# A change to a kernel

A Trainium2 kernel in Tile. Each change is traced through the code before it is run; then its result is given, and at the end why.

## The inputs

From the reference program:

~~~python
D_MODEL = 1024
BATCH = 1
SEQ = 256
DEPTH = 1
DEC_BATCH = 1
DEC_SEQ = 1024
PAST_LEN = 128
N_GROUPS = 4
D_POOL = D_MODEL
D_CONV = D_MODEL
D_FNET = D_MODEL
G_POOL = D_POOL // N_GROUPS
G_FNET = D_FNET // N_GROUPS
POOL_WINDOWS = (2, 4, 8, 16)
CONV_WIDTH = 31
CONV_PAD = CONV_WIDTH // 2
D_FF = 4 * D_MODEL
D_PLE = 256
N_BRANCH = 3
D_IN = D_POOL + 2 * D_CONV + D_FNET + N_BRANCH * D_MODEL
SPLITS = (D_POOL, D_POOL + 2 * D_CONV, D_POOL + 2 * D_CONV + D_FNET)
EPS = 1e-6
kernel_name = "hybrid_pool_conv_fourier_encoder"
_first_inputs = setup_inputs
_narrow_inputs = setup_inputs
~~~

The reference program's inputs, by name, type and shape:

~~~text
x_prompt: float32 [1, 256, 1024]
x_sample: float32 [1, 1024, 1024]
p_prompt: float32 [1, 1, 256, 256]
p_sample: float32 [1, 1, 1024, 256]
norm_mix_g: float32 [1, 1024]
w_in: float32 [1, 1024, 7168]
b_gate: float32 [1, 3072]
pool_w: float32 [1, 4, 256, 256]
pool_scale: float32 [1, 1024]
conv_w: float32 [1, 31, 1024]
conv_b: float32 [1, 1024]
conv_ln_g: float32 [1, 1024]
conv_ln_b: float32 [1, 1024]
conv_out_w: float32 [1, 1024, 1024]
fnet_w: float32 [1, 4, 256, 256]
w_o: float32 [1, 1024, 1024]
norm_ff_g: float32 [1, 1024]
w_ff1: float32 [1, 1024, 4096]
w_ff2: float32 [1, 4096, 1024]
norm_ple_g: float32 [1, 1024]
w_ple_gate: float32 [1, 1024, 1024]
w_ple_proj: float32 [1, 256, 1024]
final_norm_g: float32 [1024]
~~~

## The kernel

This version passes the check below. Parts that the changes do not touch are left out, as marked.

~~~python
from collections import deque
import numpy as np
import concourse.bass as bass
import concourse.tile as tile
from concourse import mybir
F32 = mybir.dt.float32
F32R = mybir.dt.float32r
AF = mybir.ActivationFunctionType
ALU = mybir.AluOpType
P = 128
KT = 8
S = 1024
R = 256
T = S + R
SLOT = 1288
WIDE = 1328
GAP = 15
TAPS = 31
CW = S + GAP + R
NB = ((0, 512), (512, 512), (1024, 256))
EW, OW = 642, 638
EPS = 1e-6
V_GMIX, V_GFF, V_GPLE, V_GFIN, V_BG, V_PS, V_CB, V_LG, V_LB, V_CWT = 0, 8, 16, 24, 32, 56, 64, 72, 80, 88
NV = V_CWT + KT * TAPS
NEDGE = 4 * 40
NCONST = NV + P + 10 + 1 + NEDGE
class Weights:
    def __init__(self, nc, pool, units):
        self.nc, self.pool, self.units = nc, pool, units
        self.raw, self.split = {}, {}
        self.loaded = self.prepared = self.at = 0
    def load(self, upto):
        while self.loaded < min(upto, len(self.units)):
            i = self.loaded
            if self.units[i][1] is not None:
                self.raw[i] = self.pool.tile([P, 1024], F32, tag="wr", bufs=2, name=f"wr{i}")
                self.nc.sync.dma_start(out=self.raw[i], in_=self.units[i][1])
            self.loaded += 1
    def load_into(self, tiles):
        for t in tiles:
            self.nc.sync.dma_start(out=t[:, :1024], in_=self.units[self.loaded][1])
            self.raw[self.loaded] = t[:, :1024]
            self.loaded += 1
    def operands(self):
        i = self.prepared
        self.prepared += 1
        self.split[i] = tuple(self.pool.tile([P, 1024], F32R, tag=t, bufs=3, name=f"{t}{i}") for t in ("wh", "wl"))
        return self.split[i]
    def prepare(self, upto):
        nc = self.nc
        while self.prepared < min(upto, len(self.units)):
            i = self.prepared
            self.load(i + 1)
            raw = self.raw.pop(i)
            eng = self.units[i][0]
            hi, lo = self.operands()
            if eng in "dq":
                nc.vector.tensor_copy(out=hi, in_=raw)
            else:
                nc.scalar.activation(out=hi, in_=raw, func=AF.Copy)
            (nc.gpsimd if eng in "pq" else nc.vector).tensor_tensor(
                out=lo, in0=raw, in1=hi[:, :].bitcast(F32), op=ALU.subtract)
    def next(self, ahead=2, loads=3):
        i = self.at
        self.at += 1
        self.prepare(i + 1 + ahead)
        self.load(i + loads + ahead)
        return self.split.pop(i)
def trunk_tile(tc, nc, a):
    from contextlib import ExitStack
    with ExitStack() as ctx:
        _trunk(ctx, tc, nc, a)
def _trunk(ctx, tc, nc, a):
    cp = ctx.enter_context(tc.tile_pool(name="const", bufs=1))
    wp = ctx.enter_context(tc.tile_pool(name="wts", bufs=2))
    bp = ctx.enter_context(tc.tile_pool(name="big", bufs=1))
    dp = ctx.enter_context(tc.tile_pool(name="spill", bufs=1, space=bass.MemoryType.DRAM))
    pm = ctx.enter_context(tc.tile_pool(name="pm", bufs=2, space=bass.MemoryType.PSUM))
    pq = ctx.enter_context(tc.tile_pool(name="pq", bufs=2, space=bass.MemoryType.PSUM))
    ctx.enter_context(tc.manual_schedule(engines={mybir.EngineType.SP}))
    dve, act, pe, pool, sp = nc.vector, nc.scalar, nc.tensor, nc.gpsimd, nc.sync
    BUFS = dict(R=16, F=8, v=2, c=2, q=2, s=3)
    count = [0]
    def slot(tag, dt=F32, name="x"):
        count[0] += 1
        cols = WIDE if tag in "vc" else SLOT
        return bp.tile([P, cols], dt, tag=tag, bufs=BUFS[tag], name=f"{name}{count[0]}")
    def spill(cols, name):
        count[0] += 1
        return dp.tile([P, cols], F32, tag=f"{name}{count[0]}", name=f"d_{name}{count[0]}")
    def mm_psum():
        count[0] += 1
        return pm.tile([P, 1536], F32, tag="mm", name=f"mm{count[0]}")
    def sm_psum():
        count[0] += 1
        return pq.tile([P, 512], F32, tag="sm", name=f"sm{count[0]}")
    def f32(ap):
        return ap.bitcast(F32)
    cst = cp.tile([P, NCONST], F32, name="cst")
    o = NV
    ident = cst[:, o:o + P]
    o += P
    mhalf = cst[:, o:o + 10]
    o += 10
    ones_col = cst[:, o:o + 1]
    o += 1
    edge = cst[:, o:o + NEDGE]
    mean_col = cp.tile([P, 1], F32, name="mean_col")
    dve.memset(mean_col, 1.0 / 1024.0)
    def vec(base, i):
        return cst[:, base + i:base + i + 1]
    bg = deque()
    def pump(budget):
        while bg and budget > 0:
            try:
                budget -= next(bg[0])
            except StopIteration:
                bg.popleft()
    def drain():
        pump(1e9)
    def passes(ps, w, x, wc, xo, blocks, first, last):
        (wh, wl), (xh, xl) = w, x
        for n, (ww, xx) in enumerate(((wh, xh), (wh, xl), (wl, xh))):
            for po, xb, size in blocks:
                ins = pe.matmul(ps[:, po:po + size], ww[:, wc:wc + P], xx[:, xo + xb:xo + xb + size],
                                start=first and n == 0, stop=last and n == 2)
        return ins
    TB = tuple((b, b, n) for b, n in NB)
    def mtile(ps, w, xs, wcs, blocks=TB, xo=0, first=True, last=True):
        for j, (x, wc) in enumerate(zip(xs, wcs)):
            passes(ps, w, x, wc, xo, blocks, first and j == 0, last and j == len(xs) - 1)
    def split(src, tag, name, cols=T, lo_tag=None, eng=dve):
        hi = slot(tag, dt=F32R, name=name + "h")
        lo = slot(lo_tag or tag, dt=F32R, name=name + "l")
        act.activation(out=hi[:, :cols], in_=src[:, :cols], func=AF.Copy)
        eng.tensor_tensor(out=lo[:, :cols], in0=src[:, :cols], in1=f32(hi[:, :cols]), op=ALU.subtract)
        return hi, lo
    def token_rsqrt(ss, lo=0, hi=T):
        n = (hi - lo) // P
        pc = sm_psum()
        for j in range(n):
            pe.matmul(pc[:, j:j + 1], ss[:, lo + j * P:lo + (j + 1) * P], ones_col, start=True, stop=True)
        count[0] += 1
        c = cp.tile([P, 10], F32, tag="cmp", bufs=2, name=f"cmp{count[0]}")
        r = cp.tile([P, 10], F32, tag="cmr", bufs=2, name=f"cmr{count[0]}")
        dve.tensor_scalar(out=c[:, :n], in0=pc[:, :n], scalar1=1.0 / 1024.0, scalar2=EPS,
                          op0=ALU.mult, op1=ALU.add)
        pool.tensor_tensor(out=r[:, :n], in0=c[:, :n], in1=mhalf[:, :n], op=ALU.pow)
        return r
    def token_rows(r, dst, lo=0, hi=T, by_dma=True):
        n = (hi - lo) // P
        if by_dma:
            ps = sm_psum()
            pe.matmul(ps[:n, :P], r[:, :n], ident, start=True, stop=True)
            count[0] += 1
            rt = cp.tile([10, P], F32, tag="cmt", bufs=1, name=f"cmt{count[0]}")
            act.activation(out=rt[:n, :], in_=ps[:n, :P], func=AF.Copy)
            d = dp.tile([1, T], F32, tag=f"rt{count[0]}", name=f"d_rt{count[0]}")
            sp.dma_start(out=d[:, lo:hi].rearrange("o (j p) -> (o j) p", p=P), in_=rt[:n, :])
            sp.dma_start(out=dst[:, lo:hi], in_=d[:, lo:hi].to_broadcast([P, hi - lo]))
            return
        for j0 in range(0, n, 4):
            ps = sm_psum()
            m = min(4, n - j0)
            for j in range(m):
                pe.matmul(ps[:, j * P:(j + 1) * P], r[:, j0 + j:j0 + j + 1].to_broadcast([P, P]), ident,
                          start=True, stop=True)
            act.activation(out=dst[:, lo + j0 * P:lo + (j0 + m) * P], in_=ps[:, :m * P], func=AF.Copy)
    def token_stat(ss, dst, by_dma=True):
        token_rows(token_rsqrt(ss), dst, by_dma=by_dma)
    def stat_steps(ss, dst, k0, k1):
        r = []
        return {k0: lambda: r.append(token_rsqrt(ss)), k1: lambda: token_rows(r[0], dst)}
    w_in = a["w_in"]
    folded = [spill(1024, "wf") for _ in range(8)]
    pool_in = [spill(2048, "wp") for _ in range(3)]
    w_fold = a["w_fold"]
    units = [("d", a["w_proj"][0]), ("d", a["w_proj"][1]), ("d", a["w_fnet"][0]), ("d", w_fold[0]), ("d", w_fold[1])]
    units += [("d", a["w_fnet"][1])] + [("p", w_fold[i]) for i in range(2, 6)] + [("q", w_fold[6]), ("q", w_fold[7])] + [(None, None)] * 2
    units += [("p", pool_in[g][:, n * 1024:(n + 1) * 1024]) for g in (2, 1, 0) for n in (1, 0)]
    units += [("a", w_in[24]), ("a", w_in[25])]
    units += [("a", folded[g]) for g in range(4)]
    units += [("a", a["w_sp"])]
    units += [("a", folded[4 + g]) for g in range(4)]
    for i in range(8):
        units += [("p", w_in[8 + i]), ("p", w_in[i])]
        if i < 7:
            units += [("p", w_in[26 + 2 * i]), ("p", w_in[27 + 2 * i])]
    units += [("p", w_in[40 + i]) for i in range(8)]
    units += [("d", a["w_conv"][i]) for i in range(8)]
    units += [("d", a["w_o"][i]) for i in range(8)]
    for j in range(8):
        units += [("d", a["w_ff1"][4 * j + i]) for i in range(4)]
        units += [("d", a["w_ff2"][4 * j + i]) for i in range(4)]
    units += [("q", a["w_gate"][i]) for i in range(8)] + [("p", a["w_gate"][i]) for i in range(5)]
    def row_tile(name):
        count[0] += 1
        return cp.tile([P, T], F32, tag="rb", bufs=1, name=f"{name}_{count[0]}")
    W = Weights(nc, wp, units)
    K8 = [k * P for k in range(KT)]
    def pool_raw(b, tag):
        t = slot(tag, name="wpr")
        sp.dma_start(out=t[:, :1024], in_=a["w_pool"][b])
        return t
    pt = []
    for k in range(2):
        t = slot("q", name="pT")
        sp.dma_start(out=t[:, :T], in_=a["pT"][k])
        pt.append(t)
        W.load(k + 1)
    F = []
    for k in range(KT):
        t = slot("F", name="xT")
        sp.dma_start(out=t[:, :T], in_=a["xT"][k])
        F.append(t)
    sp.dma_start(out=cst, in_=a["cst"])
    wpr = pool_raw(0, "s")
    W.load(4)
    rb = row_tile("rb")
    proj_d = spill(8 * T, "proj")
    ph, mw_t, mw_d, X = [], [], [], []
    ss = slot("c", name="ss")
    def square(k):
        if k == 0:
            act.activation(out=ss[:, :T], in_=F[k][:, :T], func=AF.Square)
        else:
            sq = slot("v", name="sq")
            if k == 1:
                pool.tensor_tensor(out=sq[:, :T], in0=F[k][:, :T], in1=F[k][:, :T], op=ALU.mult)
            else:
                act.activation(out=sq[:, :T], in_=F[k][:, :T], func=AF.Square)
            dve.tensor_tensor(out=ss[:, :T], in0=ss[:, :T], in1=sq[:, :T], op=ALU.add)
    def proj(ps, w, i, k):
        passes(ps, w, ph[k], k * 512 + (i % 4) * P, 0, TB, k == 0, k == 1)
    prj = {}
    def proj_out(i, ps):
        st = slot("R" if i < 5 else "s", name="prj")
        act.activation(out=st[:, :T], in_=ps[:, :T], func=AF.Copy)
        prj[i] = st
        if i not in (2, 3, 4):
            proj_spill(i)
    def proj_spill(i):
        sp.dma_start(out=proj_d[:, i * T:(i + 1) * T], in_=prj.pop(i)[:, :T])
    def channel_map(g, w, pm_, ps_):
        b = (g % 2) * 512
        for h in range(2):
            for k in range(2):
                co = h * 256 + k * P
                for n, (cw, ww) in enumerate(((co, w[0]), (co, w[1]), (co + 512, w[0]))):
                    pe.matmul(pm_[:, h * 256:(h + 1) * 256], ct[:, cw:cw + P], ww[:, b + k * 256:b + (k + 1) * 256],
                              start=k == 0 and n == 0, stop=k == 1 and n == 2)
        for k in range(2):
            for n in range(2):
                pe.matmul(ps_, ct[:, 1027 - g:1027 - g + P], w[n][:, b + k * 256:b + (k + 1) * 256],
                          start=k == 0 and n == 0, stop=k == 1 and n == 1)
        return pm_, ps_
    def channel_map_out(g, pm_, ps_):
        t = slot("cv"[g % 2], dt=F32R, name="mw")
        for src, h, l, n in ((pm_[:, :512], t[:, :512], t[:, 512:1024], 512),
                             (ps_[:4], mid[0][:4, g * 256:(g + 1) * 256], mid[1][:4, g * 256:(g + 1) * 256], 256)):
            act.activation(out=h, in_=src, func=AF.Copy)
            dve.tensor_tensor(out=l, in0=src, in1=f32(h), op=ALU.subtract)
        mw_t.append(t)
    def xn_scale(k):
        dve.scalar_tensor_tensor(out=F[k][:, :T], in0=F[k][:, :T], scalar=vec(V_GMIX, k), in1=rb,
                                 op0=ALU.mult, op1=ALU.mult)
    def pool_split(raw, eng):
        hi, lo = slot("R", dt=F32R, name="wph"), slot("R", dt=F32R, name="wpl")
        if eng is dve:
            dve.tensor_copy(out=hi[:, :1024], in_=raw[:, :1024])
        else:
            act.activation(out=hi[:, :1024], in_=raw[:, :1024], func=AF.Copy)
        eng.tensor_tensor(out=lo[:, :1024], in0=raw[:, :1024], in1=f32(hi[:, :1024]), op=ALU.subtract)
        return hi, lo
    first_u = []
    def fold_step(g, h, eng=act):
        w, m = W.next(0, 1), wp[g // 2]
        ps = mm_psum()
        b = (g % 2) * 512
        for k in range(4):
            for c in range(2):
                for n, (x, y) in enumerate(((0, 0), (0, 1), (1, 0))):
                    pe.matmul(ps[:, k * 256:(k + 1) * 256], w[x][:, c * 512 + k * P:c * 512 + (k + 1) * P],
                              m[y][:, b + c * 256:b + (c + 1) * 256], start=c == 0 and n == 0, stop=c == 1 and n == 2)
        src = ps[:, :1024].rearrange("p (k n j) -> p n k j", n=2, k=4)
        cols = slice(h * 512, (h + 1) * 512)
        if g == 3:
            if h == 0:
                first_u.extend((W.operands(), W.operands()))
            parts = [(src[:, 1 - n], *(t[:, cols].rearrange("p (k j) -> p k j", k=4) for t in first_u[n]))
                     for n in range(2)]
            for x, hi, lo in parts:
                act.activation(out=hi, in_=x, func=AF.Copy)
            for x, hi, lo in parts:
                dve.tensor_tensor(out=lo, in0=x, in1=f32(hi), op=ALU.subtract)
            return
        st = slot("s", name="wf")
        out = st[:, :1024].rearrange("p (n k j) -> p n k j", n=2, k=4)
        if eng is dve:
            dve.tensor_copy(out=out, in_=src)
        else:
            act.activation(out=out, in_=src, func=AF.Copy)
        sp.dma_start(out=pool_in[g].rearrange("p (n x) -> p n x", n=2)[:, :, cols],
                     in_=st[:, :1024].rearrange("p (n x) -> p n x", n=2))
    def map_step(g, w):
        return g, *channel_map(g, w, sm_psum(), sm_psum()[:, :256])
    xnh = []
    def xn_hi(k):
        hi = slot("R", dt=F32R, name="xnh")
        xnh.append(hi)
        return act.activation(out=hi[:, :T], in_=F[k][:, :T], func=AF.Copy)
    def xn_lo(k, eng=dve):
        lo = slot("R", dt=F32R, name="xnl")
        ins = eng.tensor_tensor(out=lo[:, :T], in0=F[k][:, :T], in1=f32(xnh[k][:, :T]), op=ALU.subtract)
        X.append((xnh[k], lo))
        return ins
    E = mybir.EngineType
    with tc.manual_schedule(engines={E.PE, E.DVE, E.Activation, E.Pool}):
        for k in range(2):
            hi, lo = slot("R", dt=F32R, name="ph"), slot("R", dt=F32R, name="pl")
            act.activation(out=hi[:, :T], in_=pt[k][:, :T], func=AF.Copy)
            if k == 0:
                W.prepare(1)
            dve.tensor_tensor(out=lo[:, :T], in0=pt[k][:, :T], in1=f32(hi[:, :T]), op=ALU.subtract)
            ph.append((hi, lo))
        W.prepare(2)
        w = W.next(0, 1)
        pss = [mm_psum(), mm_psum()]
        for k in range(2):
            (wh, wl), (xh, xl) = w, ph[k]
            three = (wh, xh), (wl, xh), (wh, xl)
            for j, n in ((j, n) for j in range(3) for n in range(2)) if k == 0 else (
                    (j, n) for n in range(2) for j in range(3)):
                    ww, xx = three[j]
                    wc = k * 512 + n * P
                    for po, xb, size in TB:
                        pe.matmul(pss[n][:, po:po + size], ww[:, wc:wc + P], xx[:, xb:xb + size],
                                  start=k == 0 and j == 0, stop=k == 1 and j == 2)
        square(0)
        square(1)
        proj_out(0, pss[0])
        square(2)
        ct = slot("R", dt=F32R, name="ct")
        pool.dma_start(out=ct[:, :1156], in_=a["dft"][5][:, :1156])
        proj_out(1, pss[1])
        square(3)
        W.load_into([slot("R", name="wr") for _ in range(2)])
        def proj_tile(i):
            ps = mm_psum()
            proj(ps, w, i, 0)
            proj(ps, w, i, 1)
            return ps
        proj_out(2, proj_tile(2))
        square(4)
        square(5)
        proj_out(3, proj_tile(3))
        w = W.next(0, 0)
        ps = proj_tile(4)
        square(6)
        square(7)
        proj_out(4, ps)
        W.prepare(3)
        W.load(7)
        wp = [pool_split(wpr, dve)]
        wpr = pool_raw(1, "v")
        W.prepare(4)
        W.load(8)
        ps = proj_tile(5)
        r = token_rsqrt(ss)
        proj_out(5, ps)
        proj_out(6, proj_tile(6))
        ps = mm_psum()
        proj(ps, w, 7, 0)
        token_rows(r, rb)
        proj(ps, w, 7, 1)
        proj_out(7, ps)
        W.prepare(5)
        W.load_into([slot("R", name="wr") for _ in range(2)])
        mid = [slot("q", dt=F32R, name="mid") for _ in range(2)]
        wf = W.next(0, 1)
        channel_map_out(*map_step(0, wf))
        fold_step(0, 0)
        mp = map_step(1, wf)
        W.prepare(7)
        channel_map_out(*mp)
        W.load(11)
        fold_step(0, 1)
        W.prepare(8)
        W.load(12)
        wp.append(pool_split(wpr, dve))
        xn_scale(0)
        wf = W.next(0, 1)
        channel_map_out(*map_step(2, wf))
        xn_hi(0)
        xn_lo(0)
        fold_step(1, 0, dve)
        xn_scale(1)
        mp = map_step(3, wf)
        W.prepare(10)
        channel_map_out(*mp)
        xn_hi(1)
        fold_step(1, 1)
        W.prepare(11)
        xn_lo(1)
        fold_step(2, 0)
        W.prepare(12)
        xn_scale(2)
        xn_scale(3)
        fold_step(2, 1)
        for k in (2, 3, 4):
            proj_spill(k)
        W.load(16)
        xn_hi(2)
        fold_step(3, 0)
        xn_hi(3)
        xn_lo(2)
        fold_step(3, 1)
        xn_scale(4)
        xn_lo(3)
        xn_hi(4)
        W.prepare(15)
        xn_scale(5)
        xn_lo(4)
        xn_hi(5)
        xn_scale(6)
        xn_lo(5, pool)
        xn_hi(6)
        xn_lo(6)
        xn_scale(7)
        last = xn_hi(7), xn_lo(7)
        for t in mw_t:
            mw_d.append(spill(1024, "mw"))
            sp.dma_start(out=mw_d[-1], in_=f32(t[:, :1024]))
        wu = [W.next(0, 3), W.next(0, 3)]
        pss_u = [mm_psum(), mm_psum()]
        for k in range(10):
            for n in range(2):
                j = k - 2 * n
                if 0 <= j < KT:
                    passes(pss_u[n], wu[n], X[j], K8[j], 0, TB, j == 0, j == KT - 1)
    msp_d = dp.tile([12, 1024], F32, tag="msp", name="d_msp")
    for n, t in enumerate((mid[0], mid[1], mid[0])):
        act.dma_start(out=msp_d[4 * n:4 * n + 4, :], in_=f32(t[:4, :1024]))
    def fold(k):
        x = F[k]
        t = slot("s", name="fold")
        act.activation(out=t[:, 0:513:512], in_=x[:, 0:513:512], func=AF.Copy)
        dve.tensor_tensor(out=t[:, 1:512], in0=x[:, 1:512], in1=x[:, 1023:512:-1], op=ALU.add)
        yield .62
        dve.tensor_tensor(out=t[:, 513:1024], in0=x[:, 1:512], in1=x[:, 1023:512:-1], op=ALU.subtract)
        yield .62
        dve.tensor_tensor(out=x[:, 513:640], in0=x[:, 1025:1152], in1=x[:, 1279:1152:-1], op=ALU.add)
        dve.tensor_tensor(out=x[:, 642:769], in0=x[:, 1025:1152], in1=x[:, 1279:1152:-1], op=ALU.subtract)
        act.activation(out=x[:, 512:642:129], in_=x[:, 1024:1153:128], func=AF.Copy)
# ... lines 455 to 466 left out
        s, lo, hi = u, 0, 1304
        bufs = [slot("c", name="w1"), slot("c", name="w2")]
# ... lines 469 to 488 left out
    def pair(xs, blocks=TB, between=()):
        between = dict(between)
        ws = [W.next(), W.next(1)]
        pss = [mm_psum(), mm_psum()]
        for k in range(len(xs) + 2):
            for n in range(2):
                j = k - 2 * n
                if 0 <= j < len(xs):
                    ins = passes(pss[n], ws[n], xs[j], K8[j], 0, blocks, j == 0, j == len(xs) - 1)
            if k in between:
                with tc.issue_after(ins.ins):
                    between[k]()
        return pss
    inside = {}
    def single():
        w = W.next()
        ps = mm_psum()
        for j in range(KT):
            ins = passes(ps, w, X[j], K8[j], 0, TB, j == 0, j == KT - 1)
            if j in inside:
                with tc.issue_after(ins.ins):
                    inside.pop(j)()
        return ps
    def up_evac(i, ps):
        u = slot("v", name="up")
        for c0, c1 in ((0, 8), (1032, 1040), (1296, 1304)):
            pool.memset(u[:, c0:c1], 0.0)
        act.activation(out=u[:, 8:1032], in_=ps[:, :S], func=AF.Copy)
        act.activation(out=u[:, 1040:1296], in_=ps[:, S:T], func=AF.Copy)
        return u
    gate_d = []
    def gate(i):
        ps = single()
        st = slot("s", name="gt")
        act.activation(out=st[:, :T], in_=ps[:, :T], func=AF.Sigmoid, bias=vec(V_BG, i))
        d = spill(T, "gate")
        act.dma_start(out=d, in_=st[:, :T])
        gate_d.append(d)
    Z = []
    def zsplit(k):
        Z.append(split(F[k], "svcqFFFF"[k], "z", lo_tag="svcqFFFs"[k]))
        yield 1.4
    def fold_weights(g):
        p, m = slot("s", name="wf"), slot("s", name="wf")
        act.dma_start(out=p[:, :1024], in_=w_in[16 + 2 * g])
        act.dma_start(out=m[:, :1024], in_=w_in[17 + 2 * g])
        t = row_tile("wf")
        dve.tensor_tensor(out=t[:, :1024], in0=p[:, :1024], in1=m[:, :1024], op=ALU.add)
        yield 1.14
        dve.tensor_tensor(out=m[:, :1024], in0=p[:, :1024], in1=m[:, :1024], op=ALU.subtract)
        act.dma_start(out=folded[g], in_=t[:, :1024])
        act.dma_start(out=folded[4 + g], in_=m[:, :1024])
        yield 1.14
    fold_q = [fold(k) for k in range(KT)]
    for i, ps in enumerate(pss_u):
        bg.append(pooled(7 - i, up_evac(i, ps)))
        bg.append(fold_q.pop(0))
    with tc.issue_after(last[0].ins), tc.issue_after(last[1].ins):
        pump(12)
    for i in range(2, 8):
# ... lines 549 to 552 left out
        if i < 6:
            bg.append(fold_weights(i - 2))
        with tc.issue_after(last[0].ins), tc.issue_after(last[1].ins):
            pump(13)
    bg.extend(zsplit(k) for k in range(KT - 1))
# ... lines 558 to 562 left out
    EB = ((0, 0, 322), (512, 322, 320))
    OB = ((0, 0, 320), (512, 320, 318))
    u_d = {}
    def u_evac(key, ps, blocks, cols):
# ... lines 567 to 571 left out
        if key == ("e", "sp"):
            d = dp.tile([12, EW], F32, tag="usp", name="d_usp")
            for r, c0 in enumerate((0, 0, cols)):
                act.dma_start(out=d[4 * r:4 * r + 4, :], in_=f32(st[:4, c0:c0 + cols]))
        else:
# ... lines 577 to 579 left out
    for g in (0, 1, 2, 3, "sp"):
        w = W.next()
        ps = mm_psum()
        mtile(ps, w, Z, K8, EB)
        u_evac(("e", g), ps, EB, EW)
    for g in range(4):
        w = W.next()
        ps = mm_psum()
        mtile(ps, w, Z, K8, OB, xo=EW)
        u_evac(("o", g), ps, OB, OW)
    C = [None] * 8
# ... lines 591 to 617 left out
    SW, waiting, free = [], deque(), []
    def swish_splits():
        while free and waiting:
            SW.append(split(C[waiting.popleft()], "R", "sw"))
            yield 1.4
    def layernorm():
        t = lsum[0]
        mu = slot("v", name="mu")
        def mean():
            for b, n in NB:
                ps = sm_psum()
                pe.matmul(ps[:, :n], mean_col.to_broadcast([P, P]), t[:, b:b + n], start=True, stop=True)
                act.activation(out=mu[:, b:b + n], in_=ps[:, :n], func=AF.Copy)
        inside[6] = mean
        yield 1e9
        ss = slot("v", name="lss")
        for i in range(8):
            c = C[i]
            dve.tensor_tensor(out=c[:, :T], in0=c[:, :T], in1=mu[:, :T], op=ALU.subtract)
            yield 1.4
            if i == 0:
                act.activation(out=ss[:, :T], in_=c[:, :T], func=AF.Square)
            else:
                sq = slot("c", name="lsq")
                act.activation(out=sq[:, :T], in_=c[:, :T], func=AF.Square)
                dve.tensor_tensor(out=ss[:, :T], in0=ss[:, :T], in1=sq[:, :T], op=ALU.add)
                yield 1.4
        rb = row_tile("rb")
        inside.update(stat_steps(ss, rb, 2, 6))
        yield 1e9
        yield 1e9
# ... lines 649 to 676 left out
    for i in range(16, 24):
        gate(i)
        if i == 23:
            free.append(True)
            bg.appendleft(swish_splits())
        pump(13.5)
    drain()
    def reload(d, tag="s", name="rl", cols=T, dt=F32):
        t = slot(tag, dt=dt, name=name)
        (pool if dt == F32R else sp).dma_start(out=t[:, :cols], in_=d)
        return t
    X = SW
    M = [None] * 8
    D = [None] * 6
    def dft_load(i, tag):
        D[i] = slot(tag, dt=F32R, name="dft")
        pool.dma_start(out=D[i], in_=a["dft"][i])
    def contribute(m, gt, product):
        if M[m] is None:
            M[m] = slot("F", name="m")
            product(M[m])
        else:
            product(gt)
            dve.tensor_tensor(out=M[m][:, :T], in0=M[m][:, :T], in1=gt[:, :T], op=ALU.add)
    def conv_out(m, ps, gt):
        contribute(m, gt, lambda d: dve.tensor_tensor(
            out=d[:, :T], in0=ps[:, :T], in1=gt[:, :T], op=ALU.mult))
    def pool_out(m, r, gt):
        contribute(m, gt, lambda d: dve.scalar_tensor_tensor(
            out=d[:, :T], in0=r[:, :T], scalar=vec(V_PS, m), in1=gt[:, :T], op0=ALU.mult, op1=ALU.mult))
    MW, UP = {}, {}
    def m_load(g):
        t = MW[g] = slot("v", dt=F32R, name="mw")
        pool.dma_start(out=t[:, :1024], in_=mw_d[g])
        pool.dma_start(out=t[:12, 1024:1280], in_=msp_d[:, g * 256:(g + 1) * 256])
    def u_load(g):
        UP[g] = (reload(u_d[("e", g)], "c", "ue", 2 * EW, F32R), reload(u_d[("o", g)], "c", "uo", 2 * OW, F32R))
    def usp_load():
        nonlocal usp
        usp = slot("R", dt=F32R, name="usp")
        pool.dma_start(out=usp[:12, :EW], in_=u_d[("e", "sp")])
    usp = None
    PAIRS = ((("e", 0), ("e", 128)), (("e", 256), ("e", 384)), (("e", 512), ("e", 514)),
             (("o", 127), ("o", 254)), (("o", 382), ("o", 510)), (("o", 0),))
    evac = []
    def channel_dft(g, loc):
        ue, uo = UP.pop(g)
        mw = MW.pop(g)
        pt_ = []
        for j, pair in enumerate(PAIRS):
            ps = sm_psum()
            if j < 5:
                pt_.append(slot("R", dt=F32R, name="pp"))
            for q, (par, c0) in enumerate(pair):
                out = ps[:, q * 256:(q + 1) * 256]
                u, width, mo = (ue, EW, 0) if par == "e" else (uo, OW, 256)
                for z, (uu, mm) in enumerate(((0, mo), (0, 512 + mo), (width, mo))):
                    pe.matmul(out, u[:, uu + c0:uu + c0 + P], mw[:, mm:mm + 256],
                              start=z == 0, stop=par == "o" and z == 2)
                if par == "e":
                    pe.matmul(out, usp[:12, c0:c0 + P], mw[:12, 1024:1280], start=False, stop=True)
                if j < 5:
                    loc[(par, c0)] = ((pt_[j], q * 256), (pt_[j], 512 + q * 256))
                else:
                    loc[(par, c0)] = ((pt_[0], 1024), (pt_[1], 1024))
            n = 256 * len(pair)
            (th, oh), (tl, ol) = loc[pair[0]]
            act.activation(out=th[:, oh:oh + n], in_=ps[:, :n], func=AF.Copy)
# ... lines 745 to 748 left out
    def gate_add(keep=0):
        while len(gated) > keep:
            m, y, gt = gated.pop(0)
            if m > 4:
                dve.tensor_tensor(out=y[:, :T], in0=y[:, :T], in1=gt[:, :T], op=ALU.mult)
            dve.tensor_tensor(out=M[m][:, :T], in0=M[m][:, :T], in1=y[:, :T], op=ALU.add)
    def position_dft(g, loc):
        for ct in range(2):
            m = 2 * g + ct
            gt = reload(gate_d[16 + m])
            ps = mm_psum()
            def tab(i, o0, n):
                return D[i][:, o0:o0 + n], D[i + 1][:, o0:o0 + n]
            def terms(out, *ts):
                for j, (key, (hi, lo)) in enumerate(ts):
                    (th, oh), (tl, ol) = loc[key]
                    seq = [(th, oh, hi), (tl, ol, hi)]
                    if lo is not None:
                        seq.append((th, oh, lo))
                    for n, (t, off, c) in enumerate(seq):
                        pe.matmul(out, t[:, off + ct * P:off + (ct + 1) * P], c,
                                  start=j == 0 and n == 0, stop=j == len(ts) - 1 and n == len(seq) - 1)
            terms(ps[:, 0:258], (("e", 0), tab(0, 0, 258)), (("e", 128), tab(0, 258, 258)),
                  (("e", 514), (D[0][:, 516:774], None)))
# ... lines 773 to 794 left out
            yield
    steps = [("conv", 0), ("conv", 1)] + [("pool", 0), ("pool", 1)]
    steps += [s for m in range(2, 5) for s in (("conv", m), ("pool", 2 * m - 2), ("pool", 2 * m - 1))]
    steps += [("conv", m) for m in range(5, 8)]
    def step_load(kind, m):
        if kind == "conv":
            return reload(gate_d[8 + m], "s", "gt")
        return reload(pooled_d[m], "vc"[m % 2], "pl"), reload(gate_d[m], "q", "gt")
    loc = [{} for _ in range(4)]
    ahead = deque(step_load(*s) for s in steps[:2])
    for n, (kind, m) in enumerate(steps):
        if n + 2 < len(steps):
            ahead.append(step_load(*steps[n + 2]))
        now = ahead.popleft()
        if kind == "pool":
# ... lines 810 to 815 left out
        if m == 7:
            first = channel_dft(0, loc[0])
            inside.update({0: lambda: (usp_load(), dft_load(0, "R")),
                           1: lambda: (dft_load(1, "R"), dft_load(2, "R")),
                           2: lambda: (dft_load(3, "R"), dft_load(4, "R"))})
            inside.update({k: lambda: next(first) for k in range(3, KT)})
        if m == 0:
            pss = pair(X)
        conv_out(m, pss[m] if m < 2 else single(), now)
    X = []
    with tc.manual_schedule(engines={mybir.EngineType.PE}):
        next(first)
        for _ in first:
            pass
        for g in range(4):
            pos = position_dft(g, loc[g])
            if g < 3:
                u_load(g + 1)
                chan = channel_dft(g + 1, loc[g + 1])
                for n, c in enumerate("PPPPPCPCPCPCPCPC"):
                    next(pos if c == "P" else chan)
                    if n in (7, 13):
                        with tc.issue_after(evac[-1].ins):
# ... lines 839 to 843 left out
            if g == 3:
                X += [split(M[k], "R", "mg", eng=pool) for k in range(3)]
            for n, _ in enumerate(pos):
                if g == 3 and n == 4:
                    gate_add()
    X += [split(M[k], "R", "mg", eng=pool if k == 3 else dve) for k in range(3, 5)]
    gate_add()
    X += [split(M[k], "R", "mg") for k in range(5, KT)]
    H = [None] * 8
    ss = None
    def square_sum(i, ss, h, lo=0, hi=T, tag="v", sq_tag="q"):
        if ss is None:
            ss = slot(tag, name="hss")
            act.activation(out=ss[:, lo:hi], in_=h[:, lo:hi], func=AF.Square)
        else:
            sq = slot(sq_tag, name="hsq")
            act.activation(out=sq[:, lo:hi], in_=h[:, lo:hi], func=AF.Square)
            dve.tensor_tensor(out=ss[:, lo:hi], in0=ss[:, lo:hi], in1=sq[:, lo:hi], op=ALU.add)
        return ss
    def scaled_split(h, g, name):
        hi = slot("R", dt=F32R, name=name + "h")
        lo = slot("R", dt=F32R, name=name + "l")
        act.activation(out=hi[:, :T], in_=h[:, :T], func=AF.Copy, scale=g)
        dve.scalar_tensor_tensor(out=lo[:, :T], in0=h[:, :T], scalar=g, in1=f32(hi[:, :T]),
                                 op0=ALU.mult, op1=ALU.subtract)
        return hi, lo
    def h_evac(i, ps):
        nonlocal ss
        x = reload(a["xT"][i])
        H[i] = slot("F", name="h")
        dve.tensor_tensor(out=H[i][:, :T], in0=ps[:, :T], in1=x[:, :T], op=ALU.add)
        ss = square_sum(i, ss, H[i])
    for i, ps in enumerate(pair(X)):
        h_evac(i, ps)
    for i in range(2, 8):
        h_evac(i, single())
    X = [scaled_split(H[k], vec(V_GFF, k), "hn") for k in range(KT)]
    rb = row_tile("rb")
    stat = stat_steps(ss, rb, 2, 4)
    ss = None
    XP = []
    for j in range(8):
        hid = []
        pss = pair(X, between=stat) if j == 0 else []
        for i in range(4):
            if j == 0 and i < 2:
                ps = pss[i]
            else:
                ps = single()
# ... lines 893 to 900 left out
        for q in range(4):
            w = W.next()
            pss2 = [mm_psum(), mm_psum()]
            for ks in ((0, 1), (2, 3)) if q == 0 else ((0, 1, 2, 3),):
                for n in range(2):
                    mtile(pss2[n], w, [hid[k] for k in ks], [k * 256 + n * P for k in ks],
                          first=ks[0] == 0, last=ks[-1] == 3)
            for n in range(2):
                h = H[2 * q + n]
                dve.tensor_tensor(out=h[:, :T], in0=h[:, :T], in1=pss2[n][:, :T], op=ALU.add)
                if j == 7:
                    XP.append(scaled_split(h, vec(V_GPLE, 2 * q + n), "hp"))
                    ss = square_sum(2 * q + n, ss, h, tag="s", sq_tag="R" if q < 3 else "q")
    rb2 = slot("v", name="rb2")
    stat = stat_steps(ss, rb2, 2, 4)
    kept = {}
    fs = None
    def first_gate(i, ps, pj):
        nonlocal fs
        t = slot("s", name="pg")
        for po, xo, m in TB[:2]:
            dve.tensor_tensor(out=t[:, xo:xo + m], in0=ps[:, po:po + m], in1=rb2[:, xo:xo + m], op=ALU.mult)
        act.activation(out=t[:, :S], in_=t[:, :S], func=AF.Sigmoid)
        yield
        dve.tensor_tensor(out=t[:, :S], in0=t[:, :S], in1=pj[:, :S], op=ALU.mult)
        dve.tensor_tensor(out=H[i][:, :S], in0=H[i][:, :S], in1=t[:, :S], op=ALU.add)
        yield
        sq = slot("q", name="hsq")
        act.activation(out=sq[:, :S], in_=H[i][:, :S], func=AF.Square)
        yield
        if fs is None:
            fs = sq
        else:
            dve.tensor_tensor(out=fs[:, :S], in0=fs[:, :S], in1=sq[:, :S], op=ALU.add)
    pss = pair(XP, TB[:2], stat)
    for i in range(8):
        pj = slot("s", name="pj")
        act.dma_start(out=pj[:, :S], in_=proj_d[:, i * T:i * T + S])
        if i < 2:
            ps = pss[i]
        else:
            w = W.next() if i < 7 else W.next(0, 4)
            if i > 4:
                kept[i] = w
            ps = mm_psum()
            mtile(ps, w, XP, K8, TB[:2])
        steps = first_gate(i, ps, pj)
        if i < 7:
            for _ in steps:
                pass
        if i == 3:
            pj2 = [slot("c", name="pj") for _ in range(2)]
            for h in range(2):
                sp.dma_start(out=pj2[h][:, :4 * R].rearrange("p (k t) -> p k t", t=R),
                             in_=proj_d.rearrange("p (k t) -> p k t", t=T)[:, 4 * h:4 * h + 4, S:T])
    with tc.manual_schedule(engines={E.PE, E.DVE, E.Activation, E.Pool}):
        next(steps)
        wk = slot("v", name="wk")
        tk = slot("s", name="tk")
        order = (7, 6, 5, 0, 1, 2, 3, 4)
        fs2 = wk[:, :R]
        pss = {}
        def quarter(t, n):
            return t[:, (n % 4) * R:(n % 4 + 1) * R]
        def gate_a(n):
            t = quarter(tk, n)
            dve.tensor_tensor(out=t, in0=pss[n][:, :R], in1=rb2[:, S:T], op=ALU.mult)
            act.activation(out=t, in_=t, func=AF.Sigmoid)
        def gate_b(n):
            i = order[n]
            t = quarter(tk, n)
            h = H[i][:, S:T]
            dve.tensor_tensor(out=t, in0=t, in1=quarter(pj2[i // 4], i), op=ALU.mult)
            dve.tensor_tensor(out=h, in0=h, in1=t, op=ALU.add)
        def gate_c(n, eng):
            i = order[n]
            h = H[i][:, S:T]
            sq = wk[:, (1 + n % 4) * R:(2 + n % 4) * R] if n else fs2
            act.activation(out=sq, in_=h, func=AF.Square)
            if n:
                eng.tensor_tensor(out=fs2, in0=fs2, in1=sq, op=ALU.add)
            act.activation(out=quarter(hy[i // 4], i), in_=h, func=AF.Copy, scale=vec(V_GFIN, i))
        def out_first(i, eng):
            y = H[i][:, :S]
            if eng is dve:
                dve.scalar_tensor_tensor(out=y, in0=y, scalar=vec(V_GFIN, i), in1=rb[:, :S],
                                         op0=ALU.mult, op1=ALU.mult)
            else:
                eng.tensor_tensor(out=y, in0=y, in1=rb[:, :S], op=ALU.mult)
            sp.dma_start(out=a["yT"][i][:, :S], in_=y)
        by_dve = {4: (0,), 5: (1,), 6: (2,), 7: (3,), 8: (7,)}
        by_pool = {7: (4,), 8: (5,)}
        base = W.at
        for n, i in enumerate(order):
            w = kept[i] if i in kept else W.next(0, 1)
            pss[n] = mm_psum()
            mtile(pss[n], w, XP[:4], K8[:4], ((0, S, R),), last=False)
            if n == 3:
                r = token_rsqrt(fs, 0, S)
                W.prepare(base + 3)
            if n == 4:
                hy = [slot("q", name="hy") for _ in range(2)]
                token_rows(r, rb, 0, S, by_dma=False)
            mtile(pss[n], w, XP[4:], K8[4:], ((0, S, R),), first=False)
            if n > 1:
                gate_b(n - 2)
            for m in {4: (0, 1)}.get(n, (n - 3,) if n > 4 else ()):
                gate_c(m, pool)
            for k in by_dve.get(n, ()):
                out_first(k, dve)
            if n == 1:
                next(steps)
            gate_a(n)
            if n < 2:
                next(steps, None)
            if n == 0:
                W.load_into([slot("s", name="wr") for _ in range(2)])
            if n != 2:
                W.prepare(base + n + 1)
            if 0 < n < 3:
                k = 3 + n
                act.activation(out=H[k][:, :S], in_=H[k][:, :S], func=AF.Copy, scale=vec(V_GFIN, k))
            for k in by_pool.get(n, ()):
                out_first(k, pool)
        gate_b(6)
        gate_c(5, dve)
        gate_b(7)
        gate_c(6, dve)
        gate_c(7, dve)
        for k in by_pool[8]:
            out_first(k, pool)
        out_first(6, dve)
        r = token_rsqrt(fs2, 0, R)
        for k in by_dve[8]:
            out_first(k, dve)
        token_rows(r, rb, S, T, by_dma=False)
        for q in (2, 3, 0, 1):
            y = hy[q // 2][:, (q % 2) * 2 * R:(q % 2 + 1) * 2 * R].rearrange("p (k t) -> p k t", t=R)
            dve.tensor_tensor(out=y, in0=y, in1=rb[:, None, S:T].to_broadcast([P, 2, R]), op=ALU.mult)
            (sp, act)[q % 2].dma_start(out=a["yT"][2 * q:2 * q + 2, :, S:T].rearrange("k p t -> p k t"), in_=y)
def _round12(x):
    m, e = np.frexp(x.astype(np.float32).astype(np.float64))
    return np.ldexp(np.round(m * 4096.0) / 4096.0, e).astype(np.float32)
def _dft_tables():
    t = np.zeros((6, P, SLOT), np.float64)
    lo = np.zeros((6, P, SLOT), bool)
    s = np.arange(P)[:, None].astype(np.float64)
    pi = np.pi
    def put(i, o, v):
        t[i, :, o:o + v.shape[1]] = v
    e = np.arange(258)[None, :]
    d = np.arange(256)[None, :]
    odd = 2 * d + 1
    for h in range(2):
        put(0, 258 * h, np.cos(2 * pi * (((s + 128 * h) * e) % 512) / 512) / 512)
    row = np.zeros((P, 258))
    row[126] = (1.0 - 2.0 * (e[0] % 2)) / 512
    put(0, 516, row)
    b = np.sin(2 * pi * (((s + 1) * d) % 512) / 512) / 512
    put(0, 774, b)
    b = np.sin(2 * pi * (((s + 128) * d) % 512) / 512) / 512
    b[0] = 0
    put(0, 1030, b)
    for h in range(2):
        put(2, 256 * h, np.cos(2 * pi * (((s + 128 * h) * odd) % 1024) / 1024) / 512)
        b = np.sin(2 * pi * (((s + 1 + 128 * h) * odd) % 1024) / 1024) / 512
        if h:
            b[127] /= 2
        put(2, 512 + 256 * h, b)
    put(2, 1024, np.cos(2 * pi * ((s * d) % 256) / 256) / 256)
    row = np.zeros((P, 256))
    row[127] = (1.0 - 2.0 * (d[0] % 2)) / 256
    put(4, 0, row)
    b = -np.sin(2 * pi * (((s + 1) * d) % 256) / 256) / 256
    b[127] = 0
    put(4, 256, b)
    c = np.arange(P)[None, :]
    for k in range(2):
        put(5, k * P, np.cos(2 * pi * (((s + 128 * k) * c) % 256) / 256))
        put(5, 256 + k * P, np.sin(2 * pi * (((s + 128 * k) * c) % 256) / 256))
    hi = _round12(t)
    low = _round12(t - hi)
    out = hi.copy()
    out[1], out[3] = low[0], low[2]
    out[4, :, 512:1024] = low[4, :, :512]
    out[5, :, 512:1024] = low[5, :, :512]
    out[5, :, 1027] = 1.0 - 2.0 * (np.arange(P) % 2)
    return out
def _edge_table():
    out = np.ones((4, 40), np.float32)
    for w in range(4):
        win = 2 << w
        h = win // 2
        def factor(size, t):
            cnt = min(t + h - 1, size - 1) - max(t - h, 0) + 1
            return win / cnt
        for j in range(8):
            out[w, j] = factor(S, j)
            out[w, 8 + j] = factor(S, S - 8 + j)
            out[w, 24 + j] = factor(R, j)
            out[w, 32 + j] = factor(R, R - 8 + j)
    return out.reshape(1, 160)
def _layout(i):
    f = np.float32
    def unit(w, m):
        return w.reshape(KT, P, m, P).transpose(2, 1, 0, 3).reshape(m, P, KT * P)
    out = {}
    out["xT"] = np.ascontiguousarray(np.concatenate([i["x_sample"][0], i["x_prompt"][0]], 0).T).reshape(KT, P, T)
    out["pT"] = np.ascontiguousarray(np.concatenate([i["p_sample"][0, 0], i["p_prompt"][0, 0]], 0).T).reshape(2, P, T)
    w = i["w_in"][0]
    wf = w[:, 3 * 1024:4 * 1024]
    cols = []
    mid = np.zeros((1024, P), f)
    for g in range(4):
        b = wf[:, g * 256:(g + 1) * 256]
        fold = np.zeros((1024, P), f)
        fold[:, 1:] = b[:, :128:-1]
        mid[:, g] = b[:, 128]
        cols += [b[:, :128], fold]
    out["w_in"] = unit(np.concatenate([w[:, 1024:3 * 1024]] + cols + [w[:, 4 * 1024:]], 1), 48)
# ... lines 1121 to 1130 left out
    def cols_of(v, n):
        return v.reshape(n, P).T
# ... lines 1133 to 1135 left out
    cst.append(i["conv_w"][0].reshape(TAPS, KT, P).transpose(2, 1, 0).reshape(P, KT * TAPS))
    cst += [np.eye(P, dtype=f), np.full((P, 10), -0.5, f), np.ones((P, 1), f),
            np.broadcast_to(_edge_table(), (P, 160))]
    out["cst"] = np.concatenate(cst, 1)
    out["dft"] = _dft_tables()
    return {k: np.ascontiguousarray(v, dtype=f) for k, v in out.items()}
def kernel(**inputs):
    import concourse.bacc as bacc
    from concourse.bass_utils import run_bass_kernel_spmd
    arrays = _layout({k: np.asarray(v) for k, v in inputs.items()})
    nc = bacc.Bacc("TRN2", target_bir_lowering=False, num_devices=1)
    aps = {k: nc.dram_tensor(f"in_{k}", v.shape, F32, kind="ExternalInput").ap() for k, v in arrays.items()}
    aps["yT"] = nc.dram_tensor("out_yT", (KT, P, T), F32, kind="ExternalOutput").ap()
    with tile.TileContext(nc) as tc:
        trunk_tile(tc, nc, aps)
    res = run_bass_kernel_spmd(nc, [{f"in_{k}": v for k, v in arrays.items()}], core_ids=[0])
    y = res.results[0]["out_yT"].reshape(1024, T)
    return (np.ascontiguousarray(y[:, S:].T).reshape(1, R, 1024), np.ascontiguousarray(y[:, :S].T).reshape(1, S, 1024))
~~~

## The check

Each version is built for the chip and then run in the instruction-level simulator with its race detector on. The run must end, and the outputs must be finite and agree with the reference within bounds. A version can fail by a data race, a semaphore race, a deadlock, NaN or inf, wrong values, a read of memory that it has not written, or a refusal by the build. The simulator fills memory that was never written with NaN and refuses most reads of bytes that still belong to an earlier tile. Tile gives a tile its slot at its first write; tiles of one tag take their slots in the order in which the code first writes them, while other ready work may be reordered; a deadlock over slots is found when the kernel is built.

## Change 1, to the kernel above

~~~diff
--- before.py
+++ after.py
@@ -138,8 +138,11 @@
     def token_rsqrt(ss, lo=0, hi=T):
         n = (hi - lo) // P
         pc = sm_psum()
+        parts, ones = (ss, ones_r) if isinstance(ss, tuple) else ((ss,), ones_col)
         for j in range(n):
-            pe.matmul(pc[:, j:j + 1], ss[:, lo + j * P:lo + (j + 1) * P], ones_col, start=True, stop=True)
+            for i, t in enumerate(parts):
+                pe.matmul(pc[:, j:j + 1], t[:, lo + j * P:lo + (j + 1) * P], ones,
+                          start=i == 0, stop=i == len(parts) - 1)
         count[0] += 1
         c = cp.tile([P, 10], F32, tag="cmp", bufs=2, name=f"cmp{count[0]}")
         r = cp.tile([P, 10], F32, tag="cmr", bufs=2, name=f"cmr{count[0]}")
@@ -366,7 +369,9 @@
         W.prepare(4)
         W.load(8)
         ps = proj_tile(5)
-        r = token_rsqrt(ss)
+        ones_r = cp.tile([P, 1], F32R, name="ones_r")
+        dve.tensor_copy(out=ones_r, in_=ones_col)
+        r = token_rsqrt(split(ss, "v", "ss"))
         proj_out(5, ps)
         proj_out(6, proj_tile(6))
         ps = mm_psum()
~~~

### Trace

1. Hunks, in order.
 - Hunk 1: `token_rsqrt` accepts a tuple. It then issues two accumulating matmuls per column of `pc` (tag `sm`, one PSUM bank), with `ones_r` as moving operand.
 - Hunk 2: adds `ones_r`, [P, 1] F32R in pool `const`, written by `dve.tensor_copy`. It also calls `split(ss, "v", "ss")`, which draws two F32R tiles of tag `v` (`BUFS` gives v=2). One is written by ACT and one by DVE.

2. Names and other callers. `ones_r` is read only when `ss` is a tuple, and only the hunk 2 call passes one. The later calls (`stat_steps`, `fs`, `fs2`) pass tiles or slices, so they take `((ss,), ones_col)`, with start and stop both true as before. `ones_r` is assigned before that call, and its source `ones_col` lies in `cst`, loaded by `sp.dma_start(out=cst, ...)`. No unwritten read arises here.

3. Accumulation in `pc`. For j=0: hi with start=True, stop=False, then lo with start=False, stop=True. Columns 4 and 9 go the same way. The Trainium skill's PSUM page says a start clears the written bits of the whole bank, which harms only a group still open. Each column's pair is adjacent and finished before the next start, so column j is closed by the time column j+1 clears bits. Data of closed columns stays. The sums would be correct.

4. Operands. hi and lo are written as F32R by ACT and DVE, and `ones_r` as F32R by DVE, so both matmul operands have the same dtype. A moving operand one column wide in F32R is new in this code. The Trainium skill does not say that such a width is forbidden, so this remains a small uncertainty.

5. Space, in bytes per partition.
 - `big`: R16+F8+q2+s3 = 29 tiles × 5152 = 149408, and v2+c2 = 4 × 5312 = 21248, together 170656.
 - `wts`: (2+3+3) × 4096 = 32768, giving 203424.
 - `const` rounded up to 32: cst 2560, mean_col 32, rb 5120, cmp and cmr 4 × 64 = 256, cmt 512, sum 8480, giving 211904.
 - `ones_r` adds 32: 211936. The skill's SBUF page gives about 208 KiB usable, 212992. It fits.

6. Which tiles hold tag `v` when `split` runs? Writes of the tag so far, in code order:
 - `sq` for k=1 to 7, each last read by the DVE add into `ss`;
 - then `wpr = pool_raw(1, "v")`, written by `sp.dma_start(out=t[:, :1024], in_=a["w_pool"][b])`.

 Once `square(7)`'s add is done, all `sq` tiles are dead. The live set is one tile, `wpr`, leaving one free slot.

7. Is `wpr` dead before `split`? Its only readers are in `wp.append(pool_split(wpr, dve))`, which stands after `fold_step(0, 1)`, `W.prepare(8)` and `W.load(12)`, far below the new line. So `wpr` is live across the call. The earlier `pool_split(wpr, dve)` read the other raw tile, of tag `s`.

8. Run of `split(ss, "v", "ss")`:
 - ACT `act.activation(out=hi[:, :cols], ...)`: hi takes the slot left by the last `sq`. Slots are now {wpr, hi}, both used.
 - DVE `eng.tensor_tensor(out=lo[:, :cols], ... in1=f32(hi...))`: lo needs a third slot. It cannot take hi's, since this very instruction reads hi and the PE matmuls read hi afterwards. It must wait for `wpr`.

9. Can DVE reach the readers of `wpr` first? The region is under `tc.manual_schedule(engines={E.PE, E.DVE, E.Activation, E.Pool})`, with SP manual too, so DVE keeps the code order: `ones_r` copy, lo subtract, ..., then `tensor_copy` and subtract of `pool_split(wpr, dve)`. The lo subtract waits for a release that comes only after DVE instructions behind it. That is a cycle on one engine. Even apart from this, DVE's subtracts in `channel_map_out(*map_step(0, wf))` stand before those readers and read PE work that stands behind the `pc` matmuls that need lo.

10. Could the order of first writes escape it, with hi and lo placed before `wpr`? Tiles of one tag are first written in code order, and `wpr`'s load precedes both. The cycle therefore holds on every schedule. The unchanged code needs only one free `v` slot in this stretch (the g=1 `mw` tile), which fits the count of step 6.

11. Weighing. Arithmetic, names and space close. The third live `v` tile against two slots is certain, and the slot wait is found when the kernel is built, before any simulation. The narrow F32R operand is only a possible earlier refusal. The forecast is a deadlock over the slots of tag `v`, between lo and `wpr`.

Verdict before the run: it deadlocks (chance of passing: 3 in 100).

### Result

The version deadlocked.

~~~text
DeadlockException: Deadlock detected!
Tile ssl55_315 (needed by I-317, InstTensorTensor from kernel.py::136) is waiting for a slot of tag 'v' of pool 'big' (bufs=2); all of that tag's slots are held by ssh54_314, wpr52_285.
If the tiles on a line above must be live at the same time, raise bufs= for their tag or give some of them another tag.
  line 1154, in kernel: with tile.TileContext(nc) as tc:
~~~

## Trying a fix

Step 8 found this fault: `ssl55_315`, written by I-317, needs a third slot of tag `v` (bufs=2), held by `ssh54_314` and `wpr52_285`. The low part needs another slot. Tag `c` holds only `ss` here, so `lo_tag="c"` suffices.

~~~diff
--- before.py
+++ after.py
@@ -372,5 +372,5 @@
         ones_r = cp.tile([P, 1], F32R, name="ones_r")
         dve.tensor_copy(out=ones_r, in_=ones_col)
-        r = token_rsqrt(split(ss, "v", "ss"))
+        r = token_rsqrt(split(ss, "v", "ss", lo_tag="c"))
         proj_out(5, ps)
         proj_out(6, proj_tile(6))
~~~

The low part takes the free `c` slot and the high part the `v` slot beside `wpr`. The later `mw` tiles of both tags are written after the `pc` matmuls release the parts, so no cycle remains and no space is added. The deadlock may have hidden a refusal of the one-column F32R moving operand: the other printed F32R matmuls have even widths, and 258 columns look padded. That risk is large. Chance of passing: 42 in 100.

The patched version was refused by the build.

~~~text
DOES NOT COMPILE: (Matmult: I-319)Source Kernel "kernel:"File "kernel.py",line 144 [INTERNAL_ERROR] [NCC_IXCG864] ISA check failed
 6# 0x00005641DE7F959B in bin/walrus_driver
[cut]
~~~

### A second try, on top of the first

The slot deadlock is gone, and the refusal that it hid now shows. The message, cut at its end, says that I-319, the matmul of line 144, fails the ISA check NCC_IXCG864, without naming a field. Line 144 is `pe.matmul(pc[:, j:j + 1], ..., ones,`, and the hunk 2 call makes it an F32R matmul with a moving operand and output one column wide. Every other printed F32R matmul has an even width, such as 512, 322, 318 and 258, so the width is the likely fault, with odd output offsets a second suspect. A repair can supply two equal columns of ones and a two-column output at an even offset, and read every second column of `pc`. The F32 callers must keep width one, since `ones_col` has one column.

~~~diff
--- before.py
+++ after.py
@@ -139,13 +139,13 @@
         n = (hi - lo) // P
         pc = sm_psum()
-        parts, ones = (ss, ones_r) if isinstance(ss, tuple) else ((ss,), ones_col)
+        parts, ones, m = (ss, ones_r, 2) if isinstance(ss, tuple) else ((ss,), ones_col, 1)
         for j in range(n):
             for i, t in enumerate(parts):
-                pe.matmul(pc[:, j:j + 1], t[:, lo + j * P:lo + (j + 1) * P], ones,
+                pe.matmul(pc[:, j * m:(j + 1) * m], t[:, lo + j * P:lo + (j + 1) * P], ones,
                           start=i == 0, stop=i == len(parts) - 1)
         count[0] += 1
         c = cp.tile([P, 10], F32, tag="cmp", bufs=2, name=f"cmp{count[0]}")
         r = cp.tile([P, 10], F32, tag="cmr", bufs=2, name=f"cmr{count[0]}")
-        dve.tensor_scalar(out=c[:, :n], in0=pc[:, :n], scalar1=1.0 / 1024.0, scalar2=EPS,
+        dve.tensor_scalar(out=c[:, :n], in0=pc[:, 0:n * m:m], scalar1=1.0 / 1024.0, scalar2=EPS,
                           op0=ALU.mult, op1=ALU.add)
         pool.tensor_tensor(out=r[:, :n], in0=c[:, :n], in1=mhalf[:, :n], op=ALU.pow)
@@ -370,6 +370,6 @@
         W.load(8)
         ps = proj_tile(5)
-        ones_r = cp.tile([P, 1], F32R, name="ones_r")
-        dve.tensor_copy(out=ones_r, in_=ones_col)
+        ones_r = cp.tile([P, 2], F32R, name="ones_r")
+        dve.tensor_copy(out=ones_r, in_=ones_col.to_broadcast([P, 2]))
         r = token_rsqrt(split(ss, "v", "ss", lo_tag="c"))
         proj_out(5, ps)
~~~

Ten pairs fill 20 of the 512 columns of `pc`, and columns 0, 2 to 18 carry the ten sums, so the values stay. Two F32R columns take 8 bytes, within the 32 already counted for `ones_r`. Callers with a plain tile keep width and step one. The main risk is that the refused field was another one than the width or the offset, since the message does not say. Chance of passing: 87 in 100.

The patched version passed the check.

The run confirms the whole repair in the simulator; the patched version was not run on a chip. It cures both faults and keeps the split sum of the change. The slot cure was shown by the first try's run. Width and output offset changed together, so the pass alone does not prove which of them was refused. Each sum is now computed twice. Tag `c` has no spare slot until the split has read `ss` for the last time, and tag `v` has none until the `pc` matmuls have read the high part. No other printed call passes a tuple.

## Why change 1 failed

Two rules decide the case. Tiles that must be live together need as many slots as there are tiles, and a slot wait on an engine with a fixed order must not depend on work queued behind it. The first half comes from `BUFS` and the message, the second from `tc.manual_schedule`. Before the change, `r = token_rsqrt(ss)` drew no tile of tag `v`, so `wpr` could stay live without harm. With the low part in tag `c`, the two `v` slots suffice, since `ss` leaves the other `c` slot free.

The second fault lies in the form of the F32R matmul. The build refused a matmul of line 144, with a one-column moving operand of ones and one output column. It accepted two columns at even offsets, read back with a step of two. That an even width is required fits the refusal, the pass and the other printed F32R matmuls. The instruction numbers point to the width too: I-317 is the subtract that writes lo, so I-319, if the numbers follow the code, is a matmul of column 0, whose output offset is even. This is an inference, since the message names no field and no run changes the width alone. The old F32 call used one column and was accepted, as the plain callers still are.

On a chip. The build stops while the instructions are being ordered, so no program exists and nothing reaches a chip.

The trace in hindsight. The forecast of a deadlock was right. Step 7 decided it, by showing `wpr` live across the call, with steps 8 and 9 following lo to a release that stands behind it on DVE; these steps hold.

Recounted: 29 × 5152 = 149408, 4 × 5312 = 21248, and the total with `ones_r` is 211936, below 212992. The patched version keeps that total, since its two F32R columns still fit the 32 bytes.

The doubt of step 4 proved real. Once the slot cycle was gone, the build refused the one-column matmul. Step 11 called it "only a possible earlier refusal", but it came later: the deadlock was found first and hid it. The patched version passed with two columns at even offsets. That step 11 counted the arithmetic as closed holds for the sums of step 3, which passed in that form. No step that carries the verdict rested on left-out lines.

To carry over. When a change adds a helper that draws tiles from a shared tag, count the tiles of that tag live at the new call, including a raw load issued above it and read below it. Where the engine's order is fixed, check that no needed release stands behind the waiting instruction on that queue, or waits for it by way of another engine. When a change also moves a matmul to another dtype, compare its width and offsets with those of the matmuls that already build in that dtype.
